# A change to a kernel

A Trainium2 kernel in raw Bass. Each change is traced through the code before it is run; then its result is given, and at the end why.

## The inputs

From the reference program:

~~~python
D_MODEL = 1024
BATCH = 1
SEQ = 1024
DEPTH = 2
DEC_BATCH = 8
DEC_SEQ = 1
PAST_LEN = 1024
PAGE_SIZE = 128
S5_WIDTH = D_MODEL // 2
S5_GROUP = 16
S5_GROUPS = S5_WIDTH // S5_GROUP
S5_STATE = 64
MLSTM_WIDTH = D_MODEL - S5_WIDTH
MLSTM_HEAD_DIM = 128
MLSTM_HEADS = MLSTM_WIDTH // MLSTM_HEAD_DIM
MLSTM_CHUNK = 64
ATT_HEAD_DIM = 128
ATT_HEADS = D_MODEL // ATT_HEAD_DIM
ATT_KV_HEADS = 2
ATT_GROUP = ATT_HEADS // ATT_KV_HEADS
ATT_WIDTH = ATT_HEADS * ATT_HEAD_DIM
IDX_HEADS = 8
IDX_DIM = 64
TOPK_MAX = 256
Q_BLOCK = 128
D_FF = 4 * D_MODEL
EPS = 1e-6
IN0_SIZES = (S5_WIDTH, MLSTM_WIDTH, MLSTM_WIDTH, MLSTM_WIDTH, MLSTM_WIDTH, MLSTM_HEADS, MLSTM_HEADS)
IN1_SIZES = (ATT_WIDTH, ATT_KV_HEADS * ATT_HEAD_DIM, ATT_KV_HEADS * ATT_HEAD_DIM, IDX_HEADS * IDX_DIM, IDX_DIM, IDX_HEADS)
IN0_WIDTH = sum(IN0_SIZES)
IN1_WIDTH = sum(IN1_SIZES)
kernel_name = "hybrid_s5_mlstm_dsa_decoder_step"
~~~

The reference program's inputs, by name, type and shape:

~~~text
x_prompt: float32 [1, 1024, 1024]
x_sample: float32 [8, 1, 1024]
state_s5_re: float32 [8, 32, 64]
state_s5_im: float32 [8, 32, 64]
state_mlstm_c: float32 [8, 4, 128, 128]
state_mlstm_n: float32 [8, 4, 128]
state_mlstm_m: float32 [8, 4]
cache_k: float32 [80, 128, 2, 128]
cache_v: float32 [80, 128, 2, 128]
cache_kidx: float32 [80, 128, 64]
page_table: int32 [8, 8]
norm_mix: float32 [2, 1024]
norm_mlp: float32 [2, 1024]
norm_final: float32 [1024]
w_in0: float32 [1024, 2568]
s5_lam_re: float32 [32, 64]
s5_lam_im: float32 [32, 64]
s5_log_dt: float32 [32]
s5_b_re: float32 [32, 64, 16]
s5_b_im: float32 [32, 64, 16]
s5_c_re: float32 [32, 16, 64]
s5_c_im: float32 [32, 16, 64]
s5_d: float32 [512]
w_glu: float32 [512, 512]
b_glu: float32 [512]
b_igate: float32 [4]
b_fgate: float32 [4]
w_out0: float32 [1024, 1024]
w_in1: float32 [1024, 2120]
w_out1: float32 [1024, 1024]
w_up: float32 [2, 1024, 4096]
w_down: float32 [2, 4096, 1024]
~~~

## The kernel

This version passes the check below. Parts that the changes do not touch are left out, as marked.

~~~python
import math
from contextlib import ExitStack
import concourse.bass as bass
import concourse.mybir as mybir
F32 = mybir.dt.float32
F32R = mybir.dt.float32r
I32 = mybir.dt.int32
ALU = mybir.AluOpType
ACT = mybir.ActivationFunctionType
AX_X = mybir.AxisListType.X
P = 128
D = 1024
KT = D // P
T = 1024
B = 8
N = T + B
CHUNKS = 3
CH = N // CHUNKS
TB = T // P
# ... lines 20 to 32 left out
DH = 128
MC = 128
NMC = T // MC
AH = 8
KVH = 2
AG = AH // KVH
# ... lines 39 to 48 left out
        self.sem = ctx.enter_context(nc.semaphore(name))
        self.base = 0
    def at(self, n):
        return n + self.base
    def passed(self, n):
        self.base += n
class Tiles:
    pass
class Machine:
    def __init__(self, ctx, nc, ins, outs):
        self.nc, self.ctx = nc, ctx
        self.ins, self.outs = ins, outs
        def sb(name, shape, dt=F32):
            return ctx.enter_context(nc.sbuf_tensor(name, shape, dt))
# ... lines 63 to 66 left out
        self.mark = sb("mark", [P, 4])
        self.ident = sb("ident", [P, P])
# ... lines 69 to 75 left out
        self.ps_pair = [ctx.enter_context(nc.psum_tensor(f"ps{b}", [P, 1024], F32)) for b in range(4)]
        self.ps = [self.ps_pair[b // 2][:, (b % 2) * 512:(b % 2) * 512 + 512] for b in range(8)]
# ... lines 78 to 99 left out
        self.pe_a = signal("pe_a")
        self.pe_b = signal("pe_b")
        self.pe_c = signal("pe_c")
        self.pe_d = signal("pe_d")
        self.act_a = signal("act_a")
        self.act_b = signal("act_b")
        self.act_c = signal("act_c")
        self.act_d = signal("act_d")
        self.dve_a = signal("dve_a")
        self.dve_b = signal("dve_b")
        self.dve_c = signal("dve_c")
# ... lines 111 to 137 left out
    def tile(self, stack, name, shape, side="left"):
        return stack.enter_context(self.nc.sbuf_tensor(f"{name}{self.layer}", shape, F32, side=side))
def place_wide(m, name="proj"):
    m.proj = m.tile(m.right, name, [P, 20, N], side="right")
# ... lines 142 to 169 left out
def place_mixer(m):
    m.left.close()
    m.normed = m.tile(m.mixed, "normed", [P, KT, N])
# ... lines 173 to 205 left out
        def _(sp):
            src = m.ins["x_prompt"].rearrange("b (t p) f -> p (b t) f", p=P)
            sp.dma_start(x_tok[:, 0:4, :], src[:, 0:4, :]).then_inc(m.dma_a.sem, 16)
            sp.dma_start(x_tok[:, 4:8, :], src[:, 4:8, :]).then_inc(m.dma_b.sem, 16)
            sp.dma_start(x_smp, m.ins["x_sample"].rearrange("b o f -> (b o) f")).then_inc(m.dma_c.sem, 16)
        @block.gpsimd
        def _(pool):
            nc.gpsimd.memset(m.ident[:], 0.0)
            nc.gpsimd.memset(m.ones[:], 1.0)
            nc.gpsimd.memset(m.eps[:], EPS)
            pool.drain()
            nc.gpsimd.affine_select(out=m.ident[:], in_=m.ident[:], compare_op=ALU.not_equal, fill=1.0,
                                    base=0, pattern=[[-1, P]], channel_multiplier=1).then_inc(m.consts_set.sem, 1)
# ... lines 219 to 249 left out
        def _(dve):
            nc.vector.memset(m.inv_rms[:, 0:1], 0.0).then_inc(m.set_free.sem, 2)
            nc.vector.memset(m.inv_rms[:, 1:2], 0.0).then_inc(m.unit_done.sem, 2)
            nc.vector.memset(m.inv_rms[:, 2:3], 0.0).then_inc(m.w_split.sem, 2)
            for k in range(KT):
                dve.wait_ge(m.pe_a.sem, m.pe_a.at(k + 1))
                nc.vector.tensor_copy(m.resid[:, k, 0:512], m.ps[3 * (k % 2)][:]).then_inc(m.evac_b.sem, 1)
            dve.wait_ge(m.pe_b.sem, m.pe_b.at(1))
            nc.vector.tensor_copy(m.vecs[:], m.ps[6][:, 0:48])
# ... lines 259 to 268 left out
def load_unit(sp, m, slot, j, src, raw=None):
# ... lines 270 to 272 left out
def flat(ap):
    return ap.rearrange("p a n -> p (a n)")
def parts(ap):
    return ap.bitcast(F32R)
def split_unit(pool, m, slot, j, raw=None):
# ... lines 278 to 292 left out
def unit_matmuls(pe, m, slot, j, x_hi, x_lo, ready=None):
# ... lines 294 to 299 left out
        last = product_parts(m.nc, banks, m.w_hi[:, slot, k, :], m.w_lo[:, slot, k, :], x_hi[:, k], x_lo[:, k],
                             k == 0, k == KT - 1)
# ... lines 302 to 327 left out
        ins = nc.vector.tensor_scalar(m.inv_rms[:, token_cols(c)], m.ps[6 + c % 2][:, 0:CH], 1.0 / D, EPS, ALU.mult, ALU.add)
# ... lines 329 to 360 left out
        self.flat = tile.rearrange("p a n -> p (a n)")
        self.at = 0
    def take(self, *shape, parts=P):
        n = math.prod(shape)
        ap = self.flat[0:parts, self.at:self.at + n]
        self.at += n
        assert self.at <= self.flat.shape[1], self.at
        names = "abcd"[:len(shape)]
        spec = " ".join(names)
        return ap if len(shape) == 1 else ap.rearrange(f"p ({spec}) -> p {spec}", **dict(zip(names[1:], shape[1:])))
# ... lines 371 to 379 left out
    at = a.at
# ... lines 381 to 418 left out
    at = {}
# ... lines 420 to 427 left out
    for b, slot in enumerate(((11, 6), (12, 1), (12, 6), (13, 3), (15, 5), (16, 0), (16, 4), (17, 1))):
        put(*slot, "swap_in", b)
    for b, slot in enumerate(((12, 3), (13, 0), (13, 5), (14, 0), (16, 2), (16, 7), (17, 4), (17, 7))):
        put(*slot, "swap_out", b)
    for i, slot in enumerate(((14, 4), (14, 6), (15, 0), (15, 1), (15, 2), (17, 2), (17, 5), (17, 6), (18, 1), (18, 4),
                              (18, 6))):
# ... lines 434 to 438 left out
    for slot in sorted(at):
        order += at[slot]
    return at, order, {task: n for n, task in enumerate(order)}
def phase_in0(m):
# ... lines 443 to 470 left out
    with nc.Block() as block:
# ... lines 472 to 497 left out
        def _(sp):
            def load(u):
                load_unit(sp, m, u % 2, u // 2, w_in[:, :, u * P:u * P + P])
# ... lines 501 to 1031 left out
    for slot, q in enumerate(m.side_free):
        q.passed(len([n for n in range(len(side_order) - 1) if n % 2 == slot]))
# ... lines 1034 to 1037 left out
def phase_s5_glu(m):
# ... lines 1039 to 1046 left out
    with nc.Block() as block:
        @block.sync
        def _(sp):
            for k in range(4):
                load = (m.dma_c, m.dma_d, m.dma_e, m.dma_f)[k]
                sp.dma_start(y[:, k], m.y_dram[k * P:(k + 1) * P]).then_inc(load.sem, 16)
                sp.dma_start(u[:, k], m.s5_dram[k * P:(k + 1) * P]).then_inc(load.sem, 16)
            sp.dma_start(w_glu, m.ins["w_glu"].rearrange("(k p) n -> p k n", p=P)).then_inc(m.dma_b.sem, 16)
        @block.vector
        def _(dve):
            V = nc.vector
            for k in range(4):
                load = (m.dma_c, m.dma_d, m.dma_e, m.dma_f)[k]
# ... lines 1060 to 1079 left out
        def _(act):
            for k in range(4):
                act.wait_ge(m.dve_a.sem, m.dve_a.at(k + 1))
                nc.scalar.activation(inner[:, k], inner[:, k], ACT.Tanh, scale=math.sqrt(2 / math.pi)).then_inc(m.act_a.sem, 1)
            for o in range(4):
                act.wait_ge(m.pe_a.sem, m.pe_a.at(o + 1))
                for c in range(CHUNKS):
                    last = nc.scalar.activation(gated[:, o, token_cols(c)], m.ps[3 * (o % 2) + c][:, 0:CH], ACT.Sigmoid,
                                                bias=m.b_glu[:, o:o + 1])
                last.then_inc(m.act_b.sem, 1)
# ... lines 1090 to 1103 left out
    for load in (m.dma_c, m.dma_d, m.dma_e, m.dma_f):
# ... lines 1105 to 1110 left out
    s.ig, s.lf, s.b, s.mx, s.a, s.tmp, s.mask = (a.take(N, parts=MH) for _ in range(7))
    s.sel = a.take(MH, P, parts=MH)
    s.bias = a.take(2, parts=MH)
# ... lines 1114 to 1162 left out
        def _(pool):
            nc.gpsimd.memset(s.sel, 0.0)
            nc.gpsimd.memset(s.pack, 0.0).then_inc(m.pool_b.sem, 1)
            nc.gpsimd.memset(s.mask[:, 0:T], 1.0)
            pool.drain()
            nc.gpsimd.memset(s.mask[:, 0:T:MC], 0.0)
            nc.gpsimd.affine_select(out=s.sel, in_=s.sel, compare_op=ALU.not_equal, fill=1.0, base=0,
                                    pattern=[[-1, MH], [0, P]], channel_multiplier=1).then_inc(m.pool_a.sem, 1)
# ... lines 1171 to 1230 left out
        def _(pe):
            pe.wait_ge(m.act_c.sem, m.act_c.at(1))
            for c in range(NMC):
                nc.tensor.transpose(m.ps[c // 4][:, (c % 4) * P:(c % 4) * P + P], s.pack[:, c * MC:(c + 1) * MC], m.ident[:])
            for h in range(MH):
                nc.tensor.matmul(m.ps[2][:, NMC * h:NMC * h + NMC], s.sel[:, h], s.decay_row, start=True, stop=True)
                last = nc.tensor.matmul(m.ps[3][:, 3 * B * h:3 * B * h + 3 * B], s.sel[:, h],
                                        s.rows_s.rearrange("p q b -> p (q b)"), start=True, stop=True)
            last.then_inc(m.pe_a.sem, 1)
# ... lines 1240 to 1243 left out
def phase_ml_chunks(m):
# ... lines 1245 to 1247 left out
    ps_a, ps_s, ps_k, ps_v = m.ps[0], m.ps[1], m.ps[2], m.ps[3]
    W = DH + 1
    heads = lambda bank: bank[:].rearrange("p (h t) -> p h t", h=MH)
    with nc.Block() as block:
        @block.sync
        def _(sp):
            def stage(c, slot, first):
                if not first:
                    sp.wait_ge(m.dve_e.sem, m.dve_e.at(c - 1))
                load = m.dma_b if slot else m.dma_a
# ... lines 1258 to 1269 left out
        def _(pe):
            def scores(c, slot, first):
                load = m.dma_b if slot else m.dma_a
# ... lines 1273 to 1286 left out
            def combine(c, slot, first):
# ... lines 1288 to 1298 left out
                last.then_inc(m.pe_b.sem, 1)
            def turn(c):
                pe.wait_ge(m.dve_c.sem, m.dve_c.at(c + 1))
                for h in range(MH):
                    last = nc.tensor.transpose(m.ps[4 + h][:, W:W + DH], s.h_tok[:, h], m.ident[:])
                last.then_inc(m.pe_c.sem, 1)
# ... lines 1305 to 1318 left out
            nc.tensor.transpose(ps_a[0:MH, 0:P], s.c_state[:, :, DH], m.ident[:]).then_inc(m.pe_d.sem, 1)
        @block.scalar
        def _(act):
            def chunk(c, first):
# ... lines 1323 to 1330 left out
                if not first:
                    act.wait_ge(m.pe_b.sem, m.pe_b.at(c))
# ... lines 1333 to 1337 left out
                last.then_inc(m.act_b.sem, 1)
                act.wait_ge(m.pe_b.sem, m.pe_b.at(c + 1))
# ... lines 1340 to 1343 left out
                last.then_inc(m.act_c.sem, 1)
# ... lines 1345 to 1347 left out
            act.wait_ge(m.pe_d.sem, m.pe_d.at(1))
            nc.scalar.copy(s.n_rows[0:MH, 0], ps_a[0:MH, 0:P]).then_inc(m.act_d.sem, 1)
        @block.gpsimd
        def _(pool):
            nc.gpsimd.memset(s.c_state, 0.0)
            nc.gpsimd.memset(s.v_ext, 1.0).then_inc(m.pool_b.sem, 1)
            for c in range(NMC):
                pool.wait_ge(m.act_a.sem, m.act_a.at(c + 1))
                nc.gpsimd.affine_select(out=s.decays, in_=s.decays, compare_op=ALU.is_ge, fill=0.0, base=0,
                                        pattern=[[0, MH], [1, MC]], channel_multiplier=-1).then_inc(m.pool_a.sem, 1)
        @block.vector
        def _(dve):
            V = nc.vector
            def chunk(c, slot, first):
                dve.wait_ge(m.pe_a.sem, m.pe_a.at(c + 1))
                dve.wait_ge(m.pool_a.sem, m.pool_a.at(c + 1))
                if not first:
                    dve.wait_ge(m.pe_b.sem, m.pe_b.at(c))
                V.scalar_tensor_tensor(s.probs, heads(ps_s), scale, s.decays, ALU.mult, ALU.mult).then_inc(m.dve_a.sem, 1)
                dve.wait_ge(m.act_c.sem, m.act_c.at(c + 1))
# ... lines 1368 to 1385 left out
                if not first:
                    dve.wait_ge(m.pe_c.sem, m.pe_c.at(c))
                V.tensor_tensor(s.h_tok, s.num[:, :, 0:DH], s.den[:, 0].unsqueeze(2).to_broadcast([P, MH, DH]),
                                ALU.mult).then_inc(m.dve_c.sem, 1)
                dve.wait_ge(m.pe_c.sem, m.pe_c.at(c + 1))
# ... lines 1391 to 1407 left out
def phase_ml_samples(m):
# ... lines 1409 to 1414 left out
    v_tok = c.take(MH, DH, parts=B)
    v_one = [c.take(MH, DH, parts=B) for _ in range(2)]
    q, k, v, o = (s.tail[:, 4 * i:4 * i + 4] for i in range(4))
    flat = lambda x: x.rearrange("p h v -> p (h v)")
    with nc.Block() as block:
        @block.sync
        def _(sp):
            sp.dma_start(s.n_rows[0:B * MH, 0], m.ins["state_mlstm_n"].rearrange("b h k -> (b h) k")).then_inc(m.dma_c.sem, 16)
            def load(b, slot, first):
                if not first:
                    sp.wait_ge(m.act_a.sem, m.act_a.at(b - 1))
                sem = m.dma_b if slot else m.dma_a
                sp.dma_start(c_old[slot], m.ins["state_mlstm_c"][bass.ds(b, 1)].rearrange("b h k v -> k (b h) v")
                             ).then_inc(sem.sem, 16)
# ... lines 1429 to 1433 left out
            sp.wait_ge(m.act_b.sem, m.act_b.at(1))
# ... lines 1435 to 1437 left out
        def _(pe):
# ... lines 1439 to 1442 left out
            nc.tensor.transpose(m.ps[1][:, 0:B * MH], s.n_rows[0:B * MH, 0], m.ident[0:B * MH, 0:B * MH]).then_inc(m.pe_a.sem, 1)
            pe.wait_ge(m.dve_b.sem, m.dve_b.at(1))
            nc.tensor.transpose(m.ps[2][0:B * MH, 0:P], s.nt.rearrange("p b h -> p (b h)"), m.ident[:])
            nc.tensor.matmul(m.ps[3][:, 0:MH * B], m.ones[:], s.prod.rearrange("p h b -> p (h b)"),
                             start=True, stop=True).then_inc(m.pe_b.sem, 1)
            def spread(b, slot, first):
                pe.wait_ge(m.dve_a.sem, m.dve_a.at(b + 1))
                if not first:
                    pe.wait_ge(m.dve_c.sem, m.dve_c.at(b - 1))
                nc.tensor.matmul(m.ps[4 + slot][:], m.ones[0:B, :], flat(v_one[slot]), start=True, stop=True
                                 ).then_inc(m.pe_c.sem, 1)
            def apply(b, slot):
                pe.wait_ge(m.dve_c.sem, m.dve_c.at(b + 1))
# ... lines 1456 to 1458 left out
                last.then_inc(m.pe_d.sem, 1)
# ... lines 1460 to 1469 left out
        def _(act):
            def decayed(b, slot):
# ... lines 1472 to 1477 left out
                act.wait_ge(m.dve_c.sem, m.dve_c.at(b + 1))
                out = m.dma_h if slot else m.dma_g
                act.dma_start(m.outs["s_c"][bass.ds(b, 1)].rearrange("b h k v -> k (b h) v"), c_new[slot]).then_inc(out.sem, 16)
# ... lines 1481 to 1485 left out
            act.wait_ge(m.pe_b.sem, m.pe_b.at(1))
            nc.scalar.copy(s.n_rows[0:B * MH, 1], m.ps[2][0:B * MH, 0:P]).then_inc(m.act_b.sem, 1)
        @block.vector
        def _(dve):
# ... lines 1490 to 1500 left out
            dve.wait_ge(m.pe_b.sem, m.pe_b.at(1))
# ... lines 1502 to 1509 left out
            def alone(b, slot):
                V.tensor_scalar(v_one[slot], v_tok, m.ident[0:B, bass.ds(b, 1)], None, ALU.mult).then_inc(m.dve_a.sem, 1)
            def update(b, slot, last_pair):
                dve.wait_ge(m.pe_c.sem, m.pe_c.at(b + 1))
# ... lines 1514 to 1517 left out
                last.then_inc(m.dve_c.sem, 1)
                if not last_pair:
                    alone(b + 2, slot)
                    out = m.dma_h if slot else m.dma_g
                    dve.wait_ge(m.pe_d.sem, m.pe_d.at(b + 1))
# ... lines 1523 to 1531 left out
            dve.wait_ge(m.pe_d.sem, m.pe_d.at(B))
# ... lines 1533 to 1544 left out
def phase_out(m, w_name):
# ... lines 1546 to 1549 left out
    with nc.Block() as block:
        @block.scalar
        def _(act):
            for k in range(KT):
                nc.scalar.copy(parts(x_hi[:, k]), m.normed[:, k]).then_inc(m.tiles_ready.sem, 1)
        @block.sync
        def _(sp):
            for slot in range(2):
                load_unit(sp, m, slot, 0, w[:, :, slot * P:slot * P + P])
            sp.wait_ge(m.w_loaded0.sem, m.w_loaded0.at(16))
            sp.dma_start(m.resid[:, 0:KT // 2], m.spill[:, 0:KT // 2]).then_inc(m.x_back.sem, 16)
            sp.dma_start(m.resid[:, KT // 2:], m.spill[:, KT // 2:]).then_inc(m.dma_a.sem, 16)
            with sp.Fori(1, KT // 2) as j:
                for slot in range(2):
                    load_unit(sp, m, slot, j, w[:, :, bass.ds((j * 2 + slot) * P, P)])
        @block.gpsimd
        def _(pool):
            with pool.Fori(0, KT // 2) as j:
                for slot in range(2):
                    split_unit(pool, m, slot, j)
        @block.tensor
        def _(pe):
            unit_matmuls(pe, m, 0, 0, x_hi, x_lo, ready=norm_ready(pe, m))
            unit_matmuls(pe, m, 1, 0, x_hi, x_lo)
            with pe.Fori(1, KT // 2) as j:
                for slot in range(2):
                    unit_matmuls(pe, m, slot, j, x_hi, x_lo)
        @block.vector
        def _(dve):
            for k in range(KT):
                dve.wait_ge(m.tiles_ready.sem, m.tiles_ready.at(k + 1))
                nc.vector.tensor_tensor(parts(x_lo[:, k]), m.normed[:, k], x_hi[:, k], ALU.subtract
                                        ).then_inc(m.lo_ready.sem, 1)
            for half, back in enumerate((m.x_back, m.dma_a)):
                dve.wait_ge(back.sem, back.at(16))
                with dve.Fori(half * KT // 4, (half + 1) * KT // 4) as j:
                    for slot in range(2):
                        add_unit(dve, m, slot, j * 2 + slot, j * 2 + slot)
# ... lines 1588 to 1597 left out
        last = nc.vector.tensor_tensor(x, m.ps[3 * slot + c][:, 0:CH], x, ALU.add)
    last.then_inc(m.set_free.sem, 1)
def phase_mlp(m, layer):
# ... lines 1601 to 1605 left out
    with nc.Block() as block:
        @block.gpsimd
        def _(pool):
            with pool.Fori(0, FF_GROUPS * KT) as j:
                for slot in range(2):
                    split_unit(pool, m, slot, j)
        @block.sync
        def _(sp):
            with sp.Fori(0, FF_GROUPS) as g:
                with sp.Fori(0, KT // 2) as j:
                    for slot in range(2):
                        load_unit(sp, m, slot, g * KT + j, w_up[:, :, bass.ds(g * D + (j * 2 + slot) * P, P)])
                with sp.Fori(0, KT // 2) as j:
                    for slot in range(2):
                        load_unit(sp, m, slot, g * KT + KT // 2 + j,
                                  w_down[:, bass.ds(g, 1), :, bass.ds((j * 2 + slot) * P, P)].rearrange("p a k n -> p (a k) n"))
        @block.tensor
        def _(pe):
# ... lines 1624 to 1631 left out
            def rest(g):
                with pe.Fori(1, KT // 2) as j:
                    up(g, j)
                down(g, 0, 0, True)
                down(g, 0, 1, False)
                with pe.Fori(1, KT // 2) as j:
                    for slot in range(2):
                        down(g, j, slot, False)
# ... lines 1640 to 1645 left out
        def _(act):
            norm_act(act, m, m.g_mlp[layer])
            norm_root(act, m)
            with act.Fori(0, FF_GROUPS * KT // 2) as i:
                for slot in range(2):
# ... lines 1651 to 1655 left out
                    nc.scalar.copy(parts(x), m.relu[slot]).then_inc(m.act_a.sem, 1)
        @block.vector
        def _(dve):
            norm_dve(dve, m, m.g_mlp[layer])
            dve.wait_ge(m.inv_done.sem, m.inv_done.at(1))
            def low_part(g, j, slot):
                u = j * 2 + slot
                dve.wait_ge(m.act_a.sem, m.act_a.at(g * KT + u + 1))
                nc.vector.tensor_tensor(flat(parts(m.h_lo[:, bass.ds(u, 1), :])), m.relu[slot],
                                        flat(m.h_hi[:, bass.ds(u, 1), :]), ALU.subtract).then_inc(m.dve_b.sem, 1)
            def rectify(g, j, slot, first=False):
# ... lines 1667 to 1675 left out
                nc.vector.memset(m.mark[:], 0.0).then_inc(m.set_free.sem, 1)
# ... lines 1677 to 1696 left out
def phase_final(m):
# ... lines 1698 to 1703 left out
    st = m.proj[:, 5, 0:4]
    n_out = TB + 1
    with nc.Block() as block:
# ... lines 1707 to 1719 left out
        def _(pe):
            for t in range(n_out):
                n = P if t < TB else B
                if t >= 2:
                    pe.wait_ge(m.dve_b.sem, m.dve_b.at(t - 1))
                for k in range(KT):
                    last = nc.tensor.transpose(m.ps[2 * (t % 2) + k // 4][0:n, (k % 4) * P:(k % 4 + 1) * P],
                                               m.resid[:, k, t * P:t * P + n], m.ident[:])
                last.then_inc(m.pe_a.sem, 1)
        @block.scalar
        def _(act):
            for t in range(n_out):
# ... lines 1732 to 1741 left out
                nc.scalar.activation(st[0:n, 3:4], st[0:n, 2:3], ACT.Sqrt).then_inc(m.act_b.sem, 1)
        @block.vector
        def _(dve):
            V = nc.vector
            for t in range(n_out):
# ... lines 1747 to 1752 left out
                V.reciprocal(st[0:n, 2:3], st[0:n, 2:3]).then_inc(m.dve_a.sem, 1)
# ... lines 1754 to 1758 left out
                dve.wait_ge(m.act_b.sem, m.act_b.at(t + 1))
# ... lines 1760 to 1769 left out
QT, KT1, VT1, QIT, KI, KI2 = 0, 8, 10, 12, 16, 17
# ... lines 1771 to 1775 left out
    s.v_tok = c.take(TB, KVH * DH)
    s.score = [c.take(score_width(i)) for i in range(TB)]
# ... lines 1778 to 1797 left out
    s.before = x.take(B, PAGES, parts=SB)
# ... lines 1799 to 1826 left out
        def _(pool):
            for slot in range(2):
                split_unit(pool, m, slot, 0, m.raw_first)
            pool.wait_ge(m.dma_a.sem, m.dma_a.at(16))
            split(pool, m, m.last_raw, m.last_hi[:], m.last_lo[:]).then_inc(m.pool_a.sem, 1)
            with pool.Fori(1, units // 2) as j:
                for slot in range(2):
                    split_unit(pool, m, slot, j)
# ... lines 1835 to 1861 left out
        def _(act):
            norm_act(act, m, m.g_mix[1])
            norm_root(act, m)
# ... lines 1865 to 1886 left out
def phase_rows(m):
# ... lines 1888 to 1896 left out
    with nc.Block() as block:
        @block.tensor
        def _(pe):
            for t in range(n_blocks):
# ... lines 1901 to 1907 left out
                nc.tensor.transpose(m.ps[4 + t % 2][0:n, 0:IDIM + IH], x[0:IDIM + IH, KI, cols],
                                    m.ident[0:IDIM + IH, 0:IDIM + IH]).then_inc(m.pe_a.sem, 1)
        @block.vector
        def _(dve):
# ... lines 1912 to 1920 left out
            V.tensor_copy(smp[:, 2 * KVH * DH:], m.ps[4][0:B, 0:IDIM]).then_inc(m.dve_b.sem, 1)
# ... lines 1922 to 1931 left out
        def _(act):
            for t in range(TB):
                act.wait_ge(m.pe_a.sem, m.pe_a.at(t + 1))
                nc.scalar.copy(s.v_tok[:, t], m.ps[2 * (t % 2) + 1][:, 0:KVH * DH]).then_inc(m.act_a.sem, 1)
            act.wait_ge(m.pe_a.sem, m.pe_a.at(n_blocks))
            nc.scalar.copy(smp[:, KVH * DH:2 * KVH * DH], m.ps[1][0:B, 0:KVH * DH]).then_inc(m.act_b.sem, 1)
# ... lines 1938 to 1958 left out
        def _(sp):
            sp.dma_start(s.table, m.ins["page_table"].rearrange("(a b) j -> a (b j)", a=1)).then_inc(m.dma_a.sem, 16)
            sp.wait_ge(m.dve_a.sem, m.dve_a.at(TB))
            sp.dma_start(m.outs["p_k"].rearrange("b (t p) h d -> p (b t) (h d)", p=P), k_rows).then_inc(m.stored.sem, 16)
            sp.dma_start(m.outs["p_kidx"].rearrange("b (t p) d -> p (b t) d", p=P), ki_rows).then_inc(m.stored.sem, 16)
            sp.wait_ge(m.act_a.sem, m.act_a.at(TB))
            sp.dma_start(m.outs["p_v"].rearrange("b (t p) h d -> p (b t) (h d)", p=P), s.v_tok).then_inc(m.stored.sem, 16)
            sp.wait_ge(m.dve_b.sem, m.dve_b.at(1))
            sp.wait_ge(m.act_b.sem, m.act_b.at(1))
# ... lines 1968 to 1970 left out
            sp.dma_start(m.outs["s_kidx"].rearrange("b a d -> (b a) d"), smp[:, 2 * KVH * DH:]).then_inc(m.stored.sem, 16)
# ... lines 1972 to 1980 left out
def phase_index(m):
# ... lines 1982 to 1992 left out
    first, gap = 3, 5
    with nc.Block() as block:
        @block.sync
        def _(sp):
            for b in range(B):
                for j in range(PAGES):
                    page = sp.value_load(s.table[0:1, b * PAGES + j:b * PAGES + j + 1], min_val=0, max_val=last_page)
                    sp.dma_start(pages[b][:, j], m.ins["cache_kidx"][bass.ds(page, 1)].rearrange("a p d -> p (a d)")
                                 ).then_inc(m.page_in[b].sem, 16)
        @block.tensor
        def _(pe):
# ... lines 2004 to 2014 left out
            def weights_and_new():
                pe.wait_ge(m.dve_b.sem, m.dve_b.at(1))
                nc.tensor.matmul(turned[:, 0:SB], m.ones[0:IH, :], s.w_row.rearrange("p b h -> p (b h)"), start=True, stop=True)
                nc.tensor.matmul(turned[:, SB:2 * SB], m.ones[0:IDIM, :], s.qk_new.rearrange("p b h -> p (b h)"),
                                 start=True, stop=True).then_inc(m.pe_b.sem, 1)
            def turn_keys(b):
                pe.wait_ge(m.page_in[b].sem, m.page_in[b].at(16 * PAGES))
                if b == 0:
                    pe.wait_ge(m.dve_c.sem, m.dve_c.at(1))
# ... lines 2024 to 2028 left out
                last.then_inc(m.pe_c.sem, 1)
            def key_logits(b):
# ... lines 2031 to 2035 left out
                last.then_inc(m.pe_d.sem, 1)
# ... lines 2037 to 2045 left out
            nc.tensor.transpose(turned[0:SB, 0:PAGE], s.tok_score.rearrange("p b j -> p (b j)"), m.ident[:]
                                ).then_inc(m.pe_b.sem, 1)
        @block.scalar
        def _(act):
            for n, (i, h) in enumerate(steps):
                act.wait_ge(m.pe_a.sem, m.pe_a.at(n + 1))
                if n >= 2:
                    act.wait_ge(m.dve_a.sem, m.dve_a.at(n - 1))
                w = score_width(i)
                for c in range(0, w, 512):
                    e = min(w, c + 512)
                    last = nc.scalar.activation(rect[n % 2][:, c:e], m.ps[2 * (n % 3) + c // 512][:, 0:e - c], ACT.Relu)
                last.then_inc(m.act_a.sem, 1)
        @block.vector
        def _(dve):
# ... lines 2061 to 2066 left out
            def weights_and_new():
                dve.wait_ge(m.pe_b.sem, m.pe_b.at(1))
                V.tensor_copy(s.w_all.rearrange("p b h -> p (b h)"), turned[:, 0:SB])
                V.tensor_copy(s.new_idx.rearrange("p b h -> p (b h)"), turned[:, SB:2 * SB]).then_inc(m.dve_c.sem, 1)
# ... lines 2071 to 2083 left out
            def keep_keys(b):
                dve.wait_ge(m.pe_c.sem, m.pe_c.at(b + 1))
# ... lines 2086 to 2100 left out
            dve.wait_ge(m.pe_d.sem, m.pe_d.at(B))
# ... lines 2102 to 2108 left out
            dve.wait_ge(m.pe_b.sem, m.pe_b.at(2))
            V.tensor_copy(s.page_score[:, 0:PAGE], turned[0:SB, 0:PAGE])
        @block.gpsimd
        def _(pool):
            for i in range(2, TB):
                pool.wait_ge(m.dve_a.sem, m.dve_a.at(IH * (i - 1)))
                diag = s.score[i][:, i * P:(i + 1) * P]
                nc.gpsimd.affine_select(out=diag, in_=diag, compare_op=ALU.is_ge, fill=NEG, base=0,
                                        pattern=[[-1, P]], channel_multiplier=1)
# ... lines 2118 to 2127 left out
def phase_topk(m):
# ... lines 2129 to 2132 left out
    by_act = (3, 4, 5)
# ... lines 2134 to 2144 left out
    with nc.Block() as block:
        @block.sync
        def _(sp):
            for b in range(B):
                for j in range(PAGES):
                    page = sp.value_load(s.table[0:1, b * PAGES + j:b * PAGES + j + 1], min_val=0, max_val=n_pages - 1)
                    if j == 0 and b >= 2:
                        sp.wait_ge(m.pe_b.sem, m.pe_b.at(KVH * (b - 1)))
                    sp.dma_start(k_pages[b % 2][:, j], m.ins["cache_k"][bass.ds(page, 1)].rearrange("a p h d -> p (a h d)")
                                 ).then_inc(m.page_in[b].sem, 16)
        @block.tensor
        def _(pe):
            def turn_keys(t):
# ... lines 2158 to 2160 left out
                if t >= 2:
                    pe.wait_ge(m.dve_c.sem, m.dve_c.at(t - 1))
                    pe.wait_ge(m.act_b.sem, m.act_b.at(t - 1))
# ... lines 2164 to 2166 left out
                last.then_inc(m.pe_b.sem, 1)
            def key_logits(t):
                b, g = tasks[t]
                pe.wait_ge(m.dve_c.sem, m.dve_c.at(t + 1))
                pe.wait_ge(m.act_b.sem, m.act_b.at(t + 1))
                for j in range(PAGES):
                    at = (j * B + b) * AH + g * AG
                    last = nc.tensor.matmul(s_bank[:, at:at + AG], keys_t[t % 2][:, j], s.q_s[:, b, g * AG:(g + 1) * AG],
                                            start=True, stop=True)
                last.then_inc(m.pe_c.sem, 1)
# ... lines 2177 to 2192 left out
            nc.tensor.transpose(news[:, SB:2 * SB], s.page_score[:, 0:PAGE], m.ident[0:SB, 0:SB])
            nc.tensor.matmul(news[:, 2 * SB:2 * SB + B], m.ones[0:SB, :], s.last_val, start=True, stop=True
                             ).then_inc(m.pe_d.sem, 1)
        @block.scalar
        def _(act):
            def four(i, first):
                for quarter in range(4):
                    act.wait_ge(m.dve_a.sem, m.dve_a.at(i * 4 + quarter + 1))
                    for mark, (n, x, rows) in zip(marks, sets):
                        if n in by_act:
                            last = nc.scalar.activation(mark, x, ACT.Sign, bias=s.cand[:, n:n + 1], scale=-1.0,
                                                        accum_out=s.cnt[:, n:n + 1])
                    last.then_inc(m.act_a.sem, 1)
                    if quarter % 2:
                        slot = quarter // 2
                        act.wait_ge(m.pe_b.sem, m.pe_b.at(i * 2 + slot + 1))
                        if not first:
                            act.wait_ge(m.pe_c.sem, m.pe_c.at(i * 2 + slot - 1))
                        nc.scalar.copy(keys_t[slot][:, 4:8].rearrange("p j k -> p (j k)"), m.ps[2 * slot + 1][:]
                                       ).then_inc(m.act_b.sem, 1)
            four(0, True)
            with act.Fori(1, 8) as i:
                four(i, False)
        @block.vector
        def _(dve):
# ... lines 2218 to 2222 left out
            for g in range(KVH):
                ins = V.tensor_tensor(s.new_logit[:, :, g * AG:(g + 1) * AG], s.q_s[:, :, g * AG:(g + 1) * AG],
                                      m.proj[:, KT1 + g, T:N].unsqueeze(2).to_broadcast([P, B, AG]), ALU.mult)
# ... lines 2226 to 2228 left out
            for i, x, n in sets:
                w = x.shape[1] if i else PAGES * x.shape[1]
                V.memset(s.limit[:, i:i + 1], w - 2 * TOPK + 0.5 if i in by_act else w - TOPK + 0.5)
            V.drain()
            def search(step):
# ... lines 2234 to 2241 left out
                for mark, (i, x, n) in zip(marks, sets):
                    if i not in by_act:
                        V.tensor_scalar(mark[0:n], x, s.cand[0:n, i:i + 1], 0.0, ALU.is_lt, ALU.add,
# ... lines 2245 to 2250 left out
                V.tensor_tensor(s.need[:, 1:TB], s.cnt[:, 1:TB], s.limit[:, 1:TB], ALU.subtract)
# ... lines 2252 to 2262 left out
            def four(i, first):
                for quarter in range(4):
                    search(i * 4 + quarter)
                    if quarter % 2:
                        slot = quarter // 2
                        dve.wait_ge(m.pe_b.sem, m.pe_b.at(i * 2 + slot + 1))
                        if not first:
                            dve.wait_ge(m.pe_c.sem, m.pe_c.at(i * 2 + slot - 1))
                        V.tensor_copy(keys_t[slot][:, 0:4].rearrange("p j k -> p (j k)"), m.ps[2 * slot][:]
                                      ).then_inc(m.dve_c.sem, 1)
            four(0, True)
            with dve.Fori(1, 8) as i:
# ... lines 2275 to 2283 left out
            for mark, (i, x, n) in zip(marks, sets):
                if i in by_act:
                    w = x.shape[1]
                    tau = s.tau[:, i:i + 1]
                    V.tensor_scalar(mark, x, tau, 0.0, ALU.is_gt, ALU.add, accum_out=s.cnt[:, i:i + 1])
                    V.tensor_scalar(junk[:, 0:w], x, tau, -3e38, ALU.is_le, ALU.mult)
# ... lines 2290 to 2320 left out
                V.scalar_tensor_tensor(rank[0:n, 0:w], rank[0:n, 0:w], need, equal[0:n, 0:w], ALU.is_le, ALU.mult)
                V.drain()
                V.tensor_tensor(rank[0:n, 0:w], rank[0:n, 0:w], junk[0:n, 0:w], ALU.add)
                V.drain()
                V.tensor_scalar(x, rank[0:n, 0:w], -NEG, NEG, ALU.mult, ALU.add)
                V.drain()
                if i == 0:
                    V.tensor_scalar(s.last_val, s.last_row, x[:, PAGE:PAGE + 1], None, ALU.mult).then_inc(m.dve_e.sem, 1)
            dve.wait_ge(m.pe_d.sem, m.pe_d.at(1))
            V.tensor_copy(s.mask_t.rearrange("p b j -> p (b j)"), news[:, SB:2 * SB])
            V.tensor_copy(s.mask_new, news[:, 2 * SB:2 * SB + B])
            V.tensor_copy(s.new_logit.rearrange("p b h -> p (b h)"), news[:, 0:SB])
            dve.wait_ge(m.pe_c.sem, m.pe_c.at(2 * B))
            V.drain()
            V.tensor_tensor(s.s_logit, s_bank[:].rearrange("p (j b h) -> p j b h", j=PAGES, b=B),
                            s.mask_t.rearrange("p b j -> p j b").unsqueeze(3).to_broadcast([P, PAGES, B, AH]), ALU.add)
            V.tensor_tensor(s.new_logit, s.new_logit, s.mask_new.unsqueeze(2).to_broadcast([P, B, AH]), ALU.add)
    for q in (m.dve_a, m.act_a):
        q.passed(32)
    for q in (m.dve_b, m.pe_a):
        q.passed(33)
    for q in (m.pe_b, m.pe_c, m.dve_c, m.act_b):
        q.passed(2 * B)
    for q in (m.dve_d, m.dve_e, m.pe_d):
        q.passed(1)
    for q in m.page_in:
        q.passed(16 * PAGES)
def phase_attend(m):
    nc = m.nc
# ... lines 2350 to 2512 stand in the diff
    scale = DH ** -0.5
    r = Carver(m.resid[:])
    c = Carver(m.hidden[:])
    v_pages = [t.take(PAGES, KVH * DH) for _ in range(4) for t in (r, c)]
    BH = B * AH
    n_pages = m.ins["cache_v"].shape[0]
    small, o_bank = m.ps[0], m.ps[2]
    flat3 = lambda t: t.rearrange("p b h -> p (b h)")
    flat4 = s.s_logit.rearrange("p j b h -> p (j b h)")
    by_j = s.s_logit.rearrange("p j b h -> p j (b h)")
    def load_values(queue, b):
        for j in range(PAGES):
            page = queue.value_load(s.table[0:1, b * PAGES + j:b * PAGES + j + 1], min_val=0, max_val=n_pages - 1)
            queue.dma_start(v_pages[b][:, j], m.ins["cache_v"][bass.ds(page, 1)].rearrange("a p h d -> p (a h d)")
                            ).then_inc(m.page_in[b].sem, 16)
    with nc.Block() as block:
        @block.sync
        def _(sp):
            for b in range(0, B, 2):
                load_values(sp, b)
        @block.vector
        def _(dve):
            V = nc.vector
            V.tensor_reduce(flat3(s.top), s.s_logit.rearrange("p j b h -> p (b h) j"), AX_X, ALU.max).then_inc(m.dve_a.sem, 1)
            dve.wait_ge(m.pe_a.sem, m.pe_a.at(1))
            V.reduce_max(s.top_t[:, 0:1], small[0:BH, 0:P], AX_X)
            V.drain()
            V.tensor_scalar(s.top_d, m.ident[0:BH, 0:BH], s.top_t[:, 0:1], None, ALU.mult).then_inc(m.dve_a.sem, 1)
            dve.wait_ge(m.pe_a.sem, m.pe_a.at(2))
# ... lines 2542 to 2552 left out
            V.tensor_tensor(by_j, by_j, flat3(s.total).unsqueeze(1).to_broadcast([P, PAGES, BH]), ALU.mult).then_inc(m.dve_c.sem, 1)
            V.tensor_tensor(s.new_p, s.new_p, s.total, ALU.mult)
            V.drain()
            for g in range(KVH):
                heads = slice(g * AG, (g + 1) * AG)
                V.tensor_tensor(s.new_p[:, :, heads], s.new_p[:, :, heads],
                                m.proj[:, VT1 + g, T:N].unsqueeze(2).to_broadcast([P, B, AG]), ALU.mult)
            V.drain()
            dve.wait_ge(m.pe_b.sem, m.pe_b.at(B))
            V.tensor_tensor(m.normed[:, :, T:N], o_bank[:, 0:BH].rearrange("p (b h) -> p h b", b=B),
                            s.new_p.rearrange("p b h -> p h b"), ALU.add)
        @block.scalar
        def _(act):
            load_values(act, 1)
            act.wait_ge(m.dve_b.sem, m.dve_b.at(1))
            nc.scalar.activation(flat4, flat4, ACT.Exp, scale=scale)
            nc.scalar.activation(flat3(s.new_p), flat3(s.new_p), ACT.Exp, scale=scale).then_inc(m.act_a.sem, 1)
            for b in range(3, B, 2):
                load_values(act, b)
        @block.tensor
        def _(pe):
            pe.wait_ge(m.dve_a.sem, m.dve_a.at(1))
            nc.tensor.transpose(small[0:BH, 0:P], flat3(s.top), m.ident[:]).then_inc(m.pe_a.sem, 1)
# ... lines 2576 to 2579 left out
            pe.wait_ge(m.dve_c.sem, m.dve_c.at(1))
            for b in range(B):
                pe.wait_ge(m.page_in[b].sem, m.page_in[b].at(16 * PAGES))
                for g in range(KVH):
                    at = b * AH + g * AG
                    for j in range(PAGES):
                        last = nc.tensor.matmul(o_bank[:, at:at + AG], v_pages[b][:, j, g * DH:(g + 1) * DH],
                                                s.s_logit[:, j, b, g * AG:(g + 1) * AG], start=(j == 0), stop=(j == PAGES - 1))
                last.then_inc(m.pe_b.sem, 1)
    m.pe_b.passed(B)
    for q in (m.dve_a, m.pe_a):
        q.passed(3)
    for q in (m.dve_b, m.dve_c, m.act_a):
# ... lines 2593 to 2627 left out
    arrays, ins, outs = {}, {}, {}
# ... lines 2629 to 2631 left out
        ins[name] = nc.dram_tensor(f"in_{name}", a.shape, _mybir.dt.from_np(a.dtype), kind="ExternalInput").ap()
# ... lines 2633 to 2637 left out
~~~

## The check

Each version is built for the chip and then run in the instruction-level simulator with its race detector on. The run must end, and the outputs must be finite and agree with the reference within bounds. A version can fail by a data race, a semaphore race, a deadlock, NaN or inf, wrong values, a read of memory that it has not written, or a refusal by the build. The simulator fills memory that was never written with NaN and refuses most reads of bytes that still belong to an earlier tile.

## Change 1, to the kernel above

~~~diff
--- before.py
+++ after.py
@@ -2350,163 +2350,139 @@
     s = m.l1
     scale = DH ** -0.5
     r = Carver(m.resid[:])
-    q = [r.take(P) for _ in range(2)]
     masked = [r.take(T) for _ in range(2)]
-    probs_t = r.take(TB, P)
+    probs_t = [r.take(TB, P) for _ in range(2)]
     o_tok = [r.take(DH) for _ in range(2)]
     ps_s = [m.ps_pair[0], m.ps_pair[1]]
     ps_t = m.ps_pair[2]
     ps_o, ps_ot = m.ps[6], m.ps[7]
     st = s.stat
-    k_t = m.proj
+    x = m.proj
+    heads = [(i, h) for i in range(TB) for h in range(AH)]
+    n_heads = len(heads)
+    def dve_blocks(i):
+        return (i + 1) // 2
     with nc.Block() as block:
-        n_units = TB * AH
-        @block.sync
-        def _(sp):
-            def load(n, h, slot, i, first):
-                if not first:
-                    sp.wait_ge(m.pe_a.sem, m.pe_a.at(n - 1))
-                sem = m.dma_b if slot else m.dma_a
-                sp.dma_start(q[slot], flat(m.proj[:, bass.ds(h, 1), i * P:(i + 1) * P])).then_inc(sem.sem, 16)
-            for i in range(TB):
-                if i == 0:
-                    load(0, 0, 0, 0, True)
-                    load(1, 1, 1, 0, True)
-                with sp.Fori(1 if i == 0 else 0, AH // 2) as j:
-                    for slot in range(2):
-                        load(i * AH + j * 2 + slot, j * 2 + slot, slot, i, False)
         @block.tensor
         def _(pe):
-            def scores(n, g, slot, i, first):
-                sem = m.dma_b if slot else m.dma_a
-                pe.wait_ge(sem.sem, sem.at((n - slot) * 8 + 16))
-                if not first:
+            def scores(n):
+                i, h = heads[n]
+                if n >= 2:
                     pe.wait_ge(m.dve_a.sem, m.dve_a.at(n - 1))
                 w = score_width(i)
                 for c in range(0, w, 512):
                     e = min(w, c + 512)
-                    last = nc.tensor.matmul(ps_s[slot][:, c:e], q[slot], flat(k_t[:, bass.ds(g + KT1, 1), c:e]),
+                    last = nc.tensor.matmul(ps_s[n % 2][:, c:e], x[:, QT + h, i * P:(i + 1) * P], x[:, KT1 + h // AG, c:e],
                                             start=True, stop=True)
                 last.then_inc(m.pe_a.sem, 1)
-            def turn_probs(n, slot, i, first):
+            def turn_probs(n):
+                i, h = heads[n]
                 pe.wait_ge(m.act_a.sem, m.act_a.at(n + 1))
-                if not first:
+                if n >= 1:
                     pe.wait_ge(m.act_b.sem, m.act_b.at(n))
                     pe.wait_ge(m.dve_b.sem, m.dve_b.at(n))
                 for b in range(i + 1):
-                    last = nc.tensor.transpose(ps_t[:, b * P:(b + 1) * P], masked[slot][:, b * P:(b + 1) * P], m.ident[:])
+                    last = nc.tensor.transpose(ps_t[:, b * P:(b + 1) * P], masked[n % 2][:, b * P:(b + 1) * P], m.ident[:])
                 last.then_inc(m.pe_b.sem, 1)
-            def values(n, g, i, first):
+            def values(n):
+                i, h = heads[n]
+                g = h // AG
                 pe.wait_ge(m.act_b.sem, m.act_b.at(n + 1))
                 pe.wait_ge(m.dve_b.sem, m.dve_b.at(n + 1))
-                if not first:
+                if n >= 1:
                     pe.wait_ge(m.dve_c.sem, m.dve_c.at(n))
                 for b in range(i + 1):
-                    last = nc.tensor.matmul(ps_o[:, 0:DH], probs_t[:, b], s.v_tok[:, b, bass.ds(g * DH, DH)],
+                    last = nc.tensor.matmul(ps_o[:, 0:DH], probs_t[n % 2][:, b], s.v_tok[:, b, g * DH:(g + 1) * DH],
                                             start=(b == 0), stop=(b == i))
                 last.then_inc(m.pe_c.sem, 1)
-            def turn(n, slot, first):
+            def turn(n):
                 pe.wait_ge(m.dve_c.sem, m.dve_c.at(n + 1))
-                if not first:
+                if n >= 1:
                     pe.wait_ge(m.act_c.sem, m.act_c.at(n))
-                nc.tensor.transpose(ps_ot[:, 0:P], o_tok[slot], m.ident[:]).then_inc(m.pe_d.sem, 1)
-            for i in range(TB):
-                n0 = i * AH
-                scores(n0, 0, 0, i, i == 0)
-                scores(n0 + 1, 0, 1, i, i == 0)
-                turn_probs(n0, 0, i, i == 0)
-                scores(n0 + 2, 0, 0, i, False)
-                values(n0, 0, i, i == 0)
-                turn(n0, 0, i == 0)
-                turn_probs(n0 + 1, 1, i, False)
-                scores(n0 + 3, 0, 1, i, False)
-                values(n0 + 1, 0, i, False)
-                turn(n0 + 1, 1, False)
-                with pe.Fori(1, AH // 2 - 1) as j:
-                    for slot in range(2):
-                        n = n0 + j * 2 + slot
-                        turn_probs(n, slot, i, False)
-                        scores(n + 2, (j + 1) // 2, slot, i, False)
-                        values(n, j // 2, i, False)
-                        turn(n, slot, False)
-                for slot in range(2):
-                    n = n0 + AH - 2 + slot
-                    turn_probs(n, slot, i, False)
-                    values(n, KVH - 1, i, False)
-                    turn(n, slot, False)
+                nc.tensor.transpose(ps_ot[:, 0:P], o_tok[n % 2], m.ident[:]).then_inc(m.pe_d.sem, 1)
+            scores(0)
+            scores(1)
+            for n in range(n_heads + 2):
+                if n < n_heads:
+                    turn_probs(n)
+                if n + 2 < n_heads:
+                    scores(n + 2)
+                if 0 <= n - 1 < n_heads:
+                    values(n - 1)
+                if n >= 2:
+                    turn(n - 2)
         @block.vector
         def _(dve):
             V = nc.vector
-            def mask(n, slot, i, first):
+            def mask(n):
+                i, h = heads[n]
                 w = score_width(i)
-                a = 4 * slot
+                a = 4 * (n % 4)
                 dve.wait_ge(m.pe_a.sem, m.pe_a.at(n + 1))
-                V.memset(m.mark[:, 0:1], 0.0)
-                if not first:
+                if n >= 2:
                     dve.wait_ge(m.pe_b.sem, m.pe_b.at(n - 1))
-                V.memset(m.mark[:, 1:2], 0.0)
-                V.tensor_tensor_reduce(masked[slot][:, 0:w], ps_s[slot][:, 0:w], s.score[i], 1.0, -3e38, ALU.add, ALU.max,
+                V.tensor_tensor_reduce(masked[n % 2][:, 0:w], ps_s[n % 2][:, 0:w], s.score[i], 1.0, -3e38, ALU.add, ALU.max,
                                        st[:, a:a + 1])
                 V.drain()
                 V.tensor_scalar(st[:, a + 1:a + 2], st[:, a:a + 1], -scale, None, ALU.mult).then_inc(m.dve_a.sem, 1)
-            def copy_t(n, slot, i):
-                half = (i + 1) // 2
+            def copy_t(n):
+                i, h = heads[n]
+                half = dve_blocks(i)
                 dve.wait_ge(m.pe_b.sem, m.pe_b.at(n + 1))
-                V.memset(m.mark[:, 2:3], 0.0)
-                ins = V.tensor_copy(probs_t[:, 0:half].rearrange("p a n -> p (a n)"), ps_t[:, 0:half * P]) if half else \
+                if n >= 2:
+                    dve.wait_ge(m.pe_c.sem, m.pe_c.at(n - 1))
+                ins = V.tensor_copy(probs_t[n % 2][:, 0:half].rearrange("p a n -> p (a n)"), ps_t[:, 0:half * P]) if half else \
                     V.memset(m.mark[:, 3:4], 0.0)
                 ins.then_inc(m.dve_b.sem, 1)
-            def norm(n, slot):
-                a = 4 * slot
+            def norm(n):
+                a = 4 * (n % 4)
+                dve.wait_ge(m.pe_c.sem, m.pe_c.at(n + 1))
+                if n >= 2:
+                    dve.wait_ge(m.pe_d.sem, m.pe_d.at(n - 1))
                 V.reciprocal(st[:, a + 3:a + 4], st[:, a + 2:a + 3])
                 V.drain()
-                dve.wait_ge(m.pe_c.sem, m.pe_c.at(n + 1))
-                V.tensor_scalar(o_tok[slot], ps_o[:, 0:DH], st[:, a + 3:a + 4], None, ALU.mult).then_inc(m.dve_c.sem, 1)
-            for i in range(TB):
-                n0 = i * AH
-                mask(n0, 0, i, i == 0)
-                mask(n0 + 1, 1, i, i == 0)
-                with dve.Fori(0, AH // 2 - 1) as j:
-                    for slot in range(2):
-                        n = n0 + j * 2 + slot
-                        copy_t(n, slot, i)
-                        norm(n, slot)
-                        mask(n + 2, slot, i, False)
-                for slot in range(2):
-                    n = n0 + AH - 2 + slot
-                    copy_t(n, slot, i)
-                    norm(n, slot)
+                V.tensor_scalar(o_tok[n % 2], ps_o[:, 0:DH], st[:, a + 3:a + 4], None, ALU.mult).then_inc(m.dve_c.sem, 1)
+            mask(0)
+            mask(1)
+            for n in range(n_heads + 1):
+                if n < n_heads:
+                    copy_t(n)
+                if n + 2 < n_heads:
+                    mask(n + 2)
+                if n >= 1:
+                    norm(n - 1)
         @block.scalar
         def _(act):
-            def exps(n, slot, i):
-                a = 4 * slot
+            def exps(n):
+                i, h = heads[n]
+                a = 4 * (n % 4)
                 w = score_width(i)
                 act.wait_ge(m.dve_a.sem, m.dve_a.at(n + 1))
-                nc.scalar.activation(masked[slot][:, 0:w], masked[slot][:, 0:w], ACT.Exp, bias=st[:, a + 1:a + 2],
+                nc.scalar.activation(masked[n % 2][:, 0:w], masked[n % 2][:, 0:w], ACT.Exp, bias=st[:, a + 1:a + 2],
                                      scale=scale, accum_out=st[:, a + 2:a + 3]).then_inc(m.act_a.sem, 1)
-            def rest(n, h, slot, i):
-                half = (i + 1) // 2
+            def copy_t(n):
+                i, h = heads[n]
+                half = dve_blocks(i)
                 act.wait_ge(m.pe_b.sem, m.pe_b.at(n + 1))
-                act.wait_ge(m.dve_b.sem, m.dve_b.at(n + 1))
-                nc.scalar.copy(probs_t[:, half:i + 1].rearrange("p a n -> p (a n)"), ps_t[:, half * P:(i + 1) * P]
+                if n >= 2:
+                    act.wait_ge(m.pe_c.sem, m.pe_c.at(n - 1))
+                nc.scalar.copy(probs_t[n % 2][:, half:i + 1].rearrange("p a n -> p (a n)"), ps_t[:, half * P:(i + 1) * P]
                                ).then_inc(m.act_b.sem, 1)
+            def out(n):
+                i, h = heads[n]
                 act.wait_ge(m.pe_d.sem, m.pe_d.at(n + 1))
-                nc.scalar.copy(flat(m.normed[:, bass.ds(h, 1), i * P:(i + 1) * P]), ps_ot[:, 0:P]).then_inc(m.act_c.sem, 1)
-            for i in range(TB):
-                n0 = i * AH
-                exps(n0, 0, i)
-                exps(n0 + 1, 1, i)
-                with act.Fori(0, AH // 2 - 1) as j:
-                    for slot in range(2):
-                        h = j * 2 + slot
-                        rest(n0 + h, h, slot, i)
-                        exps(n0 + h + 2, slot, i)
-                for slot in range(2):
-                    rest(n0 + AH - 2 + slot, AH - 2 + slot, slot, i)
-    m.dma_a.passed(16 * n_units // 2)
-    m.dma_b.passed(16 * n_units // 2)
-    for x in (m.pe_a, m.pe_b, m.pe_c, m.pe_d, m.act_a, m.act_b, m.act_c, m.dve_a, m.dve_b, m.dve_c):
-        x.passed(n_units)
+                nc.scalar.copy(m.normed[:, h, i * P:(i + 1) * P], ps_ot[:, 0:P]).then_inc(m.act_c.sem, 1)
+            exps(0)
+            exps(1)
+            for n in range(n_heads + 2):
+                if n < n_heads:
+                    copy_t(n)
+                if n + 2 < n_heads:
+                    exps(n + 2)
+                if n >= 2:
+                    out(n - 2)
+    for q in (m.pe_a, m.pe_b, m.pe_c, m.pe_d, m.act_a, m.act_b, m.act_c, m.dve_a, m.dve_b, m.dve_c):
+        q.passed(n_heads)
 def phase_attend_samples(m):
     nc = m.nc
     s = m.l1
~~~

### Trace

1. Hunks in order.
 - Carver: `q` goes, `probs_t` becomes a list of two, `masked` and `o_tok` keep two slots. The PSUM split stays: `ps_s` = banks 0-1 and 2-3, `ps_t` = banks 4-5, `ps_o` = bank 6, `ps_ot` = bank 7.
 - - Sync queue: the staging loads go, and with them PE's waits on `dma_a`/`dma_b`.
 - PE: unrolled over 128 (i, h) pairs. Queries are read straight from `m.proj`, and `values` and `turn` lag by one and two heads.
 - DVE: `mask` uses stat columns `4 * (n % 4)`, `copy_t` gains a `pe_c` wait, and `norm` gains a `pe_d` wait and lags by one.
 - ACT: `rest` splits into `copy_t` and `out`. The wait on `dve_b.at(n + 1)` goes, and a `pe_c` wait comes.
 - Tail: `dma_a`/`dma_b` are no longer passed; ten signals pass `n_heads`.

2. Space and operands. `m.resid` supplies 8 * 1032 = 8256 columns. The new takes are 2*1024 + 2*1024 + 2*128 = 4352, so they fit. `x[:, QT + h, i * P:(i + 1) * P]` is [128,128] with QT = 0, the same bytes that `q[slot]` copied. `x[:, KT1 + h // AG, c:e]` is tile 8 for h 0-3 and 9 for h 4-7, at most 512 wide, one bank. `s.v_tok[:, b, g * DH:(g + 1) * DH]` is the old slice made static. Stat columns now reach 15, where 7 was the highest; the width of `s.stat` is in a part left out, so it decides nothing here.

3. Are the removed DMA waits missed? They ordered `q` loads against `scores`, and `q` no longer exists. `m.proj` is only read in this phase. `dma_a` and `dma_b` receive no increments now, so leaving their bases alone is consistent.

4. Scores and mask. `scores(n)` for n >= 2 waits `dve_a.at(n - 1)`, which is `mask(n-2)`, the last reader of that `ps_s` pair. `mask(2)` writes `masked[0]` after `pe_b.at(1)`, the end of `turn_probs(0)`; that transpose itself waited `act_a.at(1)`, so `exps(0)` is finished too. At n = 127 the counts are 126 for both. The drain separates the reduce from the `tensor_scalar` that carries the increment, so `dve_a` covers both writes.

5. Stat columns reuse every four heads. Could `exps(n)` overwrite `accum_out` before `norm(n-4)` reads it? DVE issues `norm(n-4)` in trip n-3 and `mask(n)` in trip n-2. `exps(n)` waits `dve_a.at(n + 1)`, after the drain in `mask(n)`, so that reciprocal is finished. In the other direction, `norm(n)` waits `pe_c.at(n + 1)`; `values(n)` follows `turn_probs(n)`, which waited `act_a.at(n + 1)`. Both directions are ordered.

6. `probs_t`, `ps_o`, `o_tok`, `ps_ot`. Both copies wait `pe_c.at(n - 1)`, which is `values(n-2)`, the former reader of slot n%2. `values(n)` waits `act_b` and `dve_b` at n+1, and `dve_c.at(n)` frees bank 6. `norm(n)` waits `pe_d.at(n - 1)` before `o_tok[n % 2]`. `turn(n)` waits `dve_c.at(n + 1)` and `act_c.at(n)`, so bank 7 has been emptied by `out(n-1)`.

7. Deadlock? Take PE trip n = 3: `turn_probs(3)` needs `act_a` 4, and `act_b` and `dve_b` 3. ACT reaches `copy_t(2)` after trip 1's `exps(3)`, needing `dve_a` 4. DVE's `mask(3)` is in trip 1 and needs `scores(3)` from PE trip 1 and `turn_probs(1)`. DVE's `copy_t(2)` comes after `norm(0)`, which needs `values(0)` from PE trip 1. `values(2)` needs `dve_c` 2, `norm(1)` in DVE trip 2, fed by PE trip 2. `turn(1)` needs `act_c` 1, `out(0)` in ACT trip 2, fed by `turn(0)` in PE trip 2. Every wait points to an earlier trip. At the end PE trip 128 runs `values(127)` and `turn(126)`, and trip 129 runs `turn(127)`. DVE stops after `norm(127)`, ACT after `out(127)`. All ten signals gain 128. No cycle.

8. `ps_t` against the next transpose: `turn_probs(n)` waits both `act_b.at(n)` and `dve_b.at(n)`, so PE never writes while a copy reads.

9. The two copies against each other. Old ACT code had `act.wait_ge(m.dve_b.sem, m.dve_b.at(n + 1))` before its copy. What did that order? Destinations are disjoint blocks of `probs_t`, so it was not needed for SBUF data. The sources are `ps_t[:, 0:half * P]` on DVE and `ps_t[:, half * P:(i + 1) * P]` on ACT. Bank 4 is blocks 0-3, bank 5 blocks 4-7.
 - i = 0: half 0, DVE does not read `ps_t`.
 - i = 1 (n = 8..15): half 1; DVE reads block 0, ACT block 1, both in bank 4, all four quadrants.
 - i = 3: DVE blocks 0-1, ACT 2-3, bank 4 for both.
 - i = 4: DVE 0-1, ACT 2-4; bank 4 is shared.
 - i = 6: half 3; DVE 0-2, ACT 3-6; bank 4 is shared through block 3.
 - i = 7: half 4; DVE bank 4, ACT bank 5, apart.

10. Does any remaining line order the two reads? At n = 8, DVE `copy_t(8)` waits `pe_b.at(9)` and `pe_c.at(7)`; ACT `copy_t(8)` waits the same two values. Neither waits on `dve_b` or `act_b` of this head. The one transpose increment releases both engines, and PE joins them only later. The Trainium skill's PSUM page says ScalarE and VectorE touching one bank and quadrant at once is a collision even when both only read and the columns differ. The bytes are disjoint, so a checker that compares bytes or ignores read pairs would be silent; the hardware rule and the check's inclusion of bank conflicts point the other way.

11. Ranking. Deadlock, slot reuse and space close. The unordered DVE and ACT reads of bank 4, first at n = 8, are the one fault on the printed lines, and they share their release. The forecast is a PSUM bank conflict reported as a data race; the remaining doubt is whether read against read is flagged.

Verdict before the run: it fails with a data race (chance of passing: 33 in 100).

### Result

The version failed with a data race.

~~~text
PsumBankConflict: PSUM bank conflict (core 0): DVE READ(ps2) and the earlier Activation READ(ps2) both use PSUM bank 4, partitions 0-31, and nothing orders them: the earlier instruction is Activation instruction #630 and engine DVE is only synchronized with Activation instructions through #627.
Prior Instruction I-13437 : ACT TensorCopy wait:S[pe_c]>=47 out=[dt.float32@resid_set+2176:[[8256, 128], [1, 128]]] in=[dt.float32@ps2_set+128:[[1024, 128], [1, 128]]]  update:S[act_b]++1
Current Instruction I-12658 : DVE TensorCopy wait:S[pe_c]>=47 out=[dt.float32@resid_set+2048:[[8256, 128], [1, 128]]] in=[dt.float32@ps2_set:[[1024, 128], [1, 128]]]  update:S[dve_b]++1
~~~

## Trying a fix

Steps 9 and 10 found it: `ps2` columns 0 (DVE) and 128 (ACT) are `ps_t` blocks 0 and 1, so `i = 1`. Both copies wait only for `pe_c` 47 after their shared `pe_b`. ACT needs back its `dve_b` wait, the removed line at fault.

~~~diff
--- before.py
+++ after.py
@@ -2465,4 +2465,5 @@
                 half = dve_blocks(i)
                 act.wait_ge(m.pe_b.sem, m.pe_b.at(n + 1))
+                act.wait_ge(m.dve_b.sem, m.dve_b.at(n + 1))
                 if n >= 2:
                     act.wait_ge(m.pe_c.sem, m.pe_c.at(n - 1))
~~~

ACT now reads `ps_t` only after the same head's DVE copy, and the next transpose still waits for both copies. The new risk is a cycle: DVE's `copy_t(n)` needs `turn_probs(n)`, `values(n - 2)` and earlier DVE work, none of which needs ACT's `copy_t(n)`. Counts stay at 128 and no space is added. A second fault hidden behind the early stop is the main doubt. Chance of passing: 90 in 100.

The patched version passed the check.

The run confirms that one ACT wait removes the conflict; the patched version was not run on a chip. The patch cures the fault and gives up any overlap of the two copies. It also orders them at i = 7, where no bank is shared, and at i = 0 it holds ACT's copy behind a DVE memset of `m.mark`, which does not touch PSUM. "Counts stay at 128" is false: `heads` has 64 entries, so each signal gains 64. A DVE wait on `act_b.at(n + 1)` could order the copies too, untested.

## Why change 1 failed

The deciding rule is in the message and in the Trainium skill's PSUM page: two engines on one bank and quadrant must be ordered, reads against reads included. That page measured such a pair on the chip raising the collision error with wrong data, so a chip whose reads overlap would be harmed; this kernel on a chip was not run. Before the change, ACT's `dve_b` wait put its read after DVE's.

The trace in hindsight. The forecast was right. Steps 9 and 10 decided it.

Step 7 is false in "Every wait points to an earlier trip". Its own example, `mask(3)` in DVE trip 1, waits for `scores(3)` in PE trip 1, and `copy_t(2)` in DVE trip 2 waits for `turn_probs(2)` in PE trip 2. Those are the same trip. The absence of a cycle still holds: PE's waits in a trip all point to earlier trips, and DVE waits only for PE.

The head count of 128 in steps 1, 4 and 7 is false as well. `TB` and `AH` are both 8, so `heads` has 64 entries. The last head is n = 63, where both counts in step 4 are 62. PE's last two trips are 64 and 65, and each of the ten signals gains 64. The ordering arguments do not depend on that number.

Step 10 speaks of "the check's inclusion of bank conflicts", but the printed check names none; the message shows that they are reported. The doubt in step 11, whether read against read is flagged, is thereby settled: it is. The width of `s.stat` in step 2 rested on a left-out line; the patched version passes with the same 16 columns.

To carry over. When a change removes a wait between two engines that access PSUM, work out the bank and quadrants of each access for every size. Check that accesses of different engines that share a bank and quadrant stay ordered, read against read included, even when their columns are disjoint.
